# A change to a kernel

A Trainium2 kernel in Tile. Each change is traced through the code before it is run; then its result is given, and at the end why.

## The inputs

From the reference program:

~~~python
D_MODEL = 1024
BATCH = 1
SEQ = 256
DEPTH = 2
GRID_W = 64
CTX_LEN = 256
N_Q_HEADS = 8
N_KV_HEADS = 2
HEAD_DIM = 64
ATTN_WIDTH = N_Q_HEADS * HEAD_DIM
KV_WIDTH = N_KV_HEADS * HEAD_DIM
Q_BLOCK = 128
ROPE_THETA = 10000.0
POOL_WINDOWS = (2, 4, 8, 16)
N_POOL_GROUPS = 4
POOL_GROUP_DIM = 128
POOL_WIDTH = N_POOL_GROUPS * POOL_GROUP_DIM
MIX_IN_WIDTH = ATTN_WIDTH + 2 * KV_WIDTH + POOL_WIDTH
MIX_OUT_WIDTH = ATTN_WIDTH + POOL_WIDTH
CONV_WIDTH = D_MODEL
CONV_K = 3
N_EXPERTS = 16
EXPERT_FF = 1024
CAPACITY_FACTOR = 2
NORM_EPS = 1e-6
DEEPNORM_ALPHA = (2 * DEPTH) ** 0.25
DEEPNORM_BETA = (8 * DEPTH) ** -0.25
H_A = 8
NOPE = 64
ROPE_D = 32
V_A = 64
Q_LORA = 256
KV_LORA = 128
W_A = H_A * V_A
H_B = 8
HD_B = 64
W_B = H_B * HD_B
H_C = 8
HD_C = 64
W_C = H_C * HD_C
DECAY_LORA = 64
AAA_LORA = 64
MV_LORA = 32
SHIFT_COLS = 3 * W_C + DECAY_LORA + AAA_LORA
RWKV_DECAY_SCALE = 0.606531
GN_EPS = 64e-5
EPS = 1e-6
NEG_INF = -1e30
IN_COLS = sum(IN_SIZES)
def setup_inputs(seed=0):
    out = dict(first_inputs(seed))
    for name, value in second_inputs(seed + 1).items():
        if name != "x":
            out[name + "_2"] = value
    return out
def setup_inputs(seed=0):
    import zlib
    import numpy as np
    out = dict(_drawn_inputs(seed))
    spreads = {}
    factors = {'ctx': 8.0,
     'c_ctx': 3.175,
     'b_mod': 5.926,
     'q_norm_g': 8.0,
     'k_norm_g': 8.0,
     'pool_scale': 8.0,
     'mla_qa_g_2': 8.0,
     'mla_kva_g_2': 8.0,
     'mla_q_g_2': 8.0,
     'mla_knope_g_2': 8.0,
     'mla_krope_g_2': 8.0,
     'fox_q_g_2': 8.0,
     'fox_k_g_2': 8.0,
     'rwkv_k_k_2': 4.613,
     'rwkv_lnx_g_2': 6.202,
     'rwkv_lnx_b_2': 6.457}
    for name, (base, spread) in spreads.items():
        noise = np.random.default_rng([zlib.crc32(name.encode()), seed]).standard_normal(out[name].shape)
        drawn = base * np.exp(spread * noise) if base else spread * noise
        out[name] = __import__('jax').numpy.asarray(drawn.astype(out[name].dtype))
    for name, factor in factors.items():
        out[name] = (out[name] * factor).astype(out[name].dtype)
    return out
~~~

## The kernel

This version passes the check below. Parts that the changes do not touch are left out, as marked.

~~~python
import math
from contextlib import ExitStack
import numpy as np
import concourse.bass as bass
import concourse.tile as tile
from concourse import mybir
F32 = mybir.dt.float32
BF16 = mybir.dt.bfloat16
F32R = mybir.dt.float32r
U8 = mybir.dt.uint8
U32 = mybir.dt.uint32
AF = mybir.ActivationFunctionType
ALU = mybir.AluOpType
AX = mybir.AxisListType
PSUM = bass.MemoryType.PSUM
# ... lines 16 to 25 left out
def _col_list(i):
# ... lines 27 to 33 left out
    for l in range(2):
        for n in ("norm_g", "mla_qa_g", "mla_kva_g", "rwkv_mu", "rwkv_w0", "rwkv_a0",
                  "rwkv_k_k", "rwkv_k_a", "rwkv_r_k", "rwkv_lnx_g", "rwkv_lnx_b"):
            out.append((f"{n}{l}", _cols(i[n + "_2"][l])))
        for n in ("fox_q_g", "fox_k_g"):
            out.append((f"{n}{l}", _cols(np.tile(i[n + "_2"][l], 2))))
        bf = np.zeros((128, 1), np.float32)
        bf[32:40, 0] = i["fox_b_f_2"][l]
        out.append((f"fox_b_f{l}", bf))
    out.append(("rwkv_v0", _cols(i["rwkv_v0_2"][0])))
# ... lines 44 to 68 left out
def _consts():
    c = {}
    P = np.arange(128)
    ident = np.eye(128, dtype=np.float32)
    ones = np.ones((128, 128), np.float32)
    bones = (P[:, None] // 64 == P[None] // 64).astype(np.float32)
    selq = np.zeros((128, 4, 128), np.float32)
    for q in range(4):
        selq[32 * q, q] = 1.0
    selq = selq.reshape(128, 512)
    iota = np.broadcast_to(np.arange(256, dtype=np.float32), (128, 256))
    tokid = np.stack([P, P + 128], 1).astype(np.float32)
    m16 = (P[:, None] // 16 == P[None] // 16)
# ... lines 82 to 88 stand in the diff
        hsel[:64, j, 2 * j] = 1.0
# ... lines 90 to 96 stand in the diff
    inv = (np.float32(10000.0) ** (-np.arange(0, 32, 2, dtype=np.float32) / np.float32(32))).astype(np.float32)
    ang = np.concatenate([row[:, None] * inv, col[:, None] * inv], -1).astype(np.float32)
    cs, sn = np.cos(ang).astype(np.float32), np.sin(ang).astype(np.float32)
    cosi = np.repeat(cs, 2, axis=1)
    sini = np.stack([-sn, sn], -1).reshape(256, 64)
    lay = lambda t: t.reshape(2, 128, -1).transpose(1, 0, 2).reshape(128, -1)
    f1 += [("cosi", lay(cosi)), ("sini", lay(sini))]
    ang2 = (np.arange(256, dtype=np.float32)[:, None] * inv[None]).astype(np.float32)
    f2 += [("cos2", lay(np.cos(ang2).astype(np.float32))), ("sin2", lay(np.sin(ang2).astype(np.float32)))]
    c["cf"], c["cf1"], c["cf2"] = f, f1, f2
    t = np.arange(256)
    band = np.zeros((4, 256, 256), np.float32)
    for g, w in enumerate(POOL_WINDOWS):
        lo = np.maximum(t - w // 2, 0)
        hi = np.minimum(t + w // 2, 256)
        m = ((t[:, None] >= lo[None]) & (t[:, None] < hi[None])).astype(np.float32)
        band[g] = m / (hi - lo).astype(np.float32)[None] - np.eye(256, dtype=np.float32)
    c["band"] = np.ascontiguousarray(band.reshape(4, 2, 128, 256).transpose(2, 0, 1, 3).reshape(128, 2048))
    st = (P[:, None] < P[None]).astype(np.float32)
    inc = (P[:, None] <= P[None]).astype(np.float32)
# ... lines 117 to 119 left out
def _cat(n):
    return np.ascontiguousarray(np.concatenate([x for _, x in _C[n]], 1))
# ... lines 122 to 124 left out
def _prep(i):
# ... lines 126 to 129 left out
    a["ctxT"] = np.ascontiguousarray(i["ctx"][0].T)
# ... lines 131 to 136 left out
    a["pr"] = np.ascontiguousarray(np.broadcast_to(np.concatenate([rep[n] for n in sorted(_REPW)]), (128, _NREP)))
# ... lines 138 to 151 left out
class _K:
    def __init__(s, ctx, tc, I, out, dbg=None):
# ... lines 154 to 160 stand in the diff
        s.n += 1
        return f"{p}_{s.n}"
    def const(s, shape, dt=F32, name="k"):
        n = s.nm(name)
        return s.kp.tile(shape, dt, name=n, tag=n)
    def cload(s, n):
        w = sum(a.shape[1] for _, a in _C[n])
        t = s.const([128, w], name=n)
        s.nc.scalar.dma_start(t, s.I[n])
        o = 0
        for m, a in _C[n]:
# ... lines 172 to 185 stand in the diff
        s.nc.tensor.transpose(out, in_, s.ident)
    def tr2(s, out, in_, n):
        s.nc.tensor.transpose(out, in_, s.ident[:n, :n])
    def copy(s, out, in_, eng=None):
        if eng is None:
            s.flip ^= 1
            eng = "a" if s.flip else "v"
        if eng == "a":
            s.nc.scalar.copy(out, in_)
        elif eng == "v":
            s.nc.vector.tensor_copy(out, in_)
        else:
            s.nc.gpsimd.tensor_copy(out, in_)
    def aff(s, out, in_, sc, bi, eng=None):
        if eng is None:
# ... lines 201 to 211 left out
    def D(s, name, ap):
        if s.dbg is not None and name in s.dbg:
            s.nc.gpsimd.dma_start(s.dbg[name], ap)
    def col(s, n, a=0, b=None):
        o = _COLO[n]
        w = _COLW[n]
        return s.pc[:, o + a:o + (w if b is None else b)]
    def setup(s):
        nc, I = s.nc, s.I
        s.pc = s.const([128, _NCOL], name="pc")
        nc.scalar.dma_start(s.pc, I["pc"])
        s.cload("cf")
        s.prt = s.const([128, _NREP], name="prt")
        nc.scalar.dma_start(s.prt, I["pr"])
        s.mh = s.const([128, 1], name="mh")
# ... lines 227 to 229 left out
    def slot(s, name="wt"):
        return s.ring.tile([128, s.rw], F32, name=s.nm(name), tag="ring")
    def load_cols(s, src, c0, c1, name="wt"):
# ... lines 233 to 237 left out
    def load_rows(s, src, name="wt"):
# ... lines 239 to 253 left out
    def modcols(s, l, j, name):
# ... lines 255 to 260 left out
        for c in range(2 if l == 0 and j < 2 else 1):
            src = pt[:, :256].rearrange("p (i q r) -> p q i r", i=2, q=4)[:, :, :, 16 * c]
# ... lines 263 to 294 left out
        for tt in range(2):
# ... lines 296 to 302 left out
        for tt in range(2):
# ... lines 304 to 308 left out
        for (tt, hf), p in Y.items():
# ... lines 310 to 327 left out
    def fold(s, g, b, scale, shift):
        A = s.tiny(8, "fA")
        Bc = s.tiny(8, "fB")
        s.nc.vector.tensor_tensor(A, g, scale, op=ALU.mult)
# ... lines 332 to 345 left out
        for tt in range(2):
# ... lines 347 to 349 left out
    def block1(s):
        nc, I = s.nc, s.I
# ... lines 352 to 362 left out
        cT = s.w(8, "cT").rearrange("p (k t) -> p k t", k=8)
# ... lines 364 to 377 left out
        for l in range(2):
# ... lines 379 to 388 left out
            A, Bc = s.fold(s.col(f"ln_mix_g{l}"), s.col(f"ln_mix_b{l}"), m[l, 4][:, 0, :], m[l, 3][:, 0, :])
# ... lines 390 to 406 left out
    def qkrope(s, out, src, nh, g, rot):
        nc = s.nc
        sv = src.rearrange("p (h d) -> p h d", d=64)
        sq = s.w(2, "sq")[:, :nh * 64]
# ... lines 411 to 434 left out
    def mixer0(s, uT, ucT, m):
        nc, I = s.nc, s.I
# ... lines 437 to 466 left out
        for tt in range(2):
# ... lines 468 to 476 left out
        wp = s.load_cols(wi, 768, 1280)
        pn = s.w(4, "pn").rearrange("p (t d) -> p t d", t=2)
        for tt in range(2):
# ... lines 480 to 504 left out
        for j in range(4):
            PT = [s.w(4, "PT").rearrange("p (k t) -> p k t", k=4) for _ in range(2)]
            for tt in range(2):
                sp = [s.A("s") for _ in range(2)]
                P = [s.w(2, "P") for _ in range(2)]
# ... lines 510 to 525 left out
            po = s.B("po")
            for k in range(4):
                for g in range(2):
                    s.mm(po[64 * g:64 * g + 64, :256], V[:, k, 64 * g:64 * g + 64], PT[g][:, k, :], k == 0, k == 3,
                         tile_position=(0, 64 * g))
# ... lines 531 to 533 left out
        for tt in range(2):
# ... lines 535 to 541 left out
    def mixer1(s, xhat, m):
        nc, I = s.nc, s.I
        A, Bc = s.fold(s.col("ln_ffn_g0"), s.col("ln_ffn_b0"), m[1, 1][:, 0, :], m[1, 0][:, 0, :])
# ... lines 545 to 549 left out
        for hf in range(2):
            w = [s.load_cols(wc, 1024 * i + 512 * hf, 1024 * i + 512 * hf + 512) for i in (1, 2, 0)]
            for f4 in range(4):
                f = 4 * hf + f4
                pc = s.A("cv")
                pb = s.B("cvb")
# ... lines 556 to 579 left out
    def moe(s, l, xhat, A, Bc):
        nc, I = s.nc, s.I
# ... lines 582 to 586 left out
        for tt in range(2):
# ... lines 588 to 602 left out
        for tt in range(2):
# ... lines 604 to 622 left out
        for tt in range(2):
# ... lines 624 to 642 left out
        for e in range(16):
            ph = []
            for W in (I["w_exp_gate"], I["w_exp_up"]):
                p = s.B("gu")[:, :256]
                for hf in range(2):
                    w = s.load_rows(W[l, e, 512 * hf:512 * hf + 512, :])
                    for k in range(4):
                        for q in range(4):
                            s.mm(p[32 * q:32 * q + 32], xe2[hf][:, k, 32 * e:32 * e + 32],
                                 w[:, k, 256 * q:256 * q + 256], hf == 0 and k == 0, hf == 1 and k == 3,
                                 tile_position=(0, 32 * q))
                ph.append(p)
            sg = s.w(1, "sg")
            nc.scalar.activation(sg, ph[0], AF.Silu)
            nc.vector.tensor_tensor(sg, sg, ph[1], op=ALU.mult)
            pt = s.B("ht")
            for i in range(2):
                s.tr(pt[:, 128 * i:128 * i + 128], sg[:, 128 * i:128 * i + 128])
            hT = s.w(1, "hT").rearrange("p (i q c) -> p i q c", i=2, q=4)
            s.copy(hT.rearrange("p i q c -> p (i q c)"), pt[:, :256], "v")
            C = s.w(1, "C")
            nc.vector.tensor_scalar(C, s.iota, ig[:, e:e + 1], ig[:, 16 + e:17 + e], ALU.is_equal, ALU.mult)
            py = s.B("ye")[:, :256]
            for hf in range(2):
                w = s.load_rows(I["w_exp_down"][l, e, 512 * hf:512 * hf + 512, :])
                for k in range(4):
                    kt = 4 * hf + k
                    for q in range(4):
                        s.mm(py[32 * q:32 * q + 32], hT[:, kt % 2, kt // 2, :], w[:, k, 256 * q:256 * q + 256],
                             kt == 0, kt == 7, tile_position=(0, 32 * q))
            ye = s.w(1, "ye")
            s.copy(ye, py, "a")
            for tt in range(2):
                for q in range(4):
                    s.mm(F[q][:, 256 * tt:256 * tt + 256], C[32 * q:32 * q + 32, 128 * tt:128 * tt + 128],
                         ye[32 * q:32 * q + 32, :], e == 0 and tt == 0, e == 15, tile_position=(32 * q, 0),
                         skip_group_check=True)
        if s.dbg is not None and f"f{l}" in s.dbg:
            ft = s.w(8, "fdbg").rearrange("p (t d) -> p t d", t=2)
            for q in range(4):
                s.copy(ft[:, :, 256 * q:256 * q + 256], F[q].rearrange("p (t d) -> p t d", t=2))
            s.D(f"f{l}", ft)
        return s.y_moe(F), h
    def setup2(s):
        nc = s.nc
        s.imask = s.const([128, 512], U8, name="imask")
        imf = s.w(2, "imf")
        nc.scalar.dma_start(imf, s.I["imask"])
# ... lines 691 to 696 stand in the diff
        for l in range(2):
            t = s.const([128, 32], name="hb")
            for i, n in enumerate(("rwkv_w0", "rwkv_a0", "rwkv_v0")):
                if n == "rwkv_v0":
                    if l == 0:
                        continue
                    src = s.col(n)
                else:
                    src = s.col(f"{n}{l}")
                nc.vector.tensor_scalar_mul(t[:, 4 * i:4 * i + 4], src, 0.5)
            nc.vector.tensor_scalar(t[:, 12:16], s.col(f"rwkv_k_a{l}"), -1.0, 1.0, ALU.mult, ALU.add)
            nc.vector.tensor_scalar(t[:, 16:29], s.col(f"rwkv_mu{l}"), -1.0, 1.0, ALU.mult, ALU.add)
            s.hb.append(t)
# ... lines 710 to 720 stand in the diff
        hi = s.wp.tile([128, 1024], F32R, name=s.nm("wh"), tag="wh", bufs=s.wb["sp"])
        lo = s.wp.tile([128, 1024], F32R, name=s.nm("wl"), tag="wl", bufs=s.wb["sp"])
        hi = hi.rearrange("p (k n) -> p k n", n=n)
        lo = lo.rearrange("p (k n) -> p k n", n=n)
        s.split(src, hi, lo)
        return hi, lo
    def mm3(s, out, w, x, c0=0):
        wh, wl = w
# ... lines 729 to 735 left out
    def pairs(s, win, c0, n, hn):
        for c in range(0, n, 256):
            raw = s.load_cols(win, c0 + c, c0 + c + 256)
            p = s.A("pj")
            for i in range(2):
                s.mm3(p[:, 256 * i:256 * i + 256], s.split_w(raw[:, :, 128 * i:128 * i + 128]), hn)
# ... lines 742 to 748 stand in the diff
            t = s.w(1, "sxt")
            i = idx + j
            nc.gpsimd.tensor_scalar(t, b[:, j, 0:256], s.col(f"rwkv_mu{l}", i, i + 1), 1.0, ALU.mult, ALU.mult)
            nc.vector.scalar_tensor_tensor(out[:, j, :], b[:, j, 1:257], s.hb[l][:, 16 + i:17 + i], t,
                                           op0=ALU.mult, op1=ALU.add)
    def gate_T(s, win, c0, hn):
# ... lines 755 to 761 stand in the diff
        return u
    def o_parts(s):
        return [s.wp.tile([128, 4, 256], F32R, name=s.nm(n), tag=n, bufs=1) for n in ("oh", "ol")]
    def attn(s, prep, qT, kT, v, aug, scale, u):
        nc = s.nc
        oh, ol = s.o_parts()
        for g in range(2):
            po = s.B("po").rearrange("p (j t) -> p j t", j=2)
            for par in range(2):
                hs = [4 * g + par, 4 * g + par + 2]
                ppt = [s.B("ppt") for _ in range(2)]
                for h in hs:
                    if prep is not None:
                        prep(h)
                for tt in range(2):
                    n = 128 * (tt + 1)
                    sp = s.B("sp").rearrange("p (i k) -> p i k", i=2)
                    for i, h in enumerate(hs):
                        o = sp[:, i, :n]
                        s.mm(o, qT(h, tt), kT(h, n), True, False)
                        if aug is not None:
                            s.mm(o, *aug(h, tt, n), False, False)
                        s.mm(o[:, n - 128:n], s.identb, s.maskb, False, True)
                    mx = s.tiny(2, "mx")
                    sm = s.tiny(2, "sm")
                    P = s.wp.tile([128, 2, 256], F32, name=s.nm("P"), tag="P", bufs=2)
                    nc.vector.tensor_reduce(mx, sp[:, :, :n], axis=AX.X, op=ALU.max)
                    nc.vector.tensor_scalar_mul(mx, mx, -float(scale))
                    for i in range(2):
                        nc.scalar.activation(P[:, i, :n], sp[:, i, :n], AF.Exp, bias=mx[:, i:i + 1],
                                             scale=float(scale), accum_out=sm[:, i:i + 1])
                    nc.vector.reciprocal(sm, sm)
                    for i in range(2):
                        nc.gpsimd.tensor_scalar(P[:, i, :n], P[:, i, :n], sm[:, i:i + 1], 0.5, ALU.mult, ALU.mult)
                        if tt == 0:
                            s.tr(ppt[i][:, 0:128], P[:, i, 0:128])
                        else:
                            s.tr(ppt[i][:, 128:256], P[:, i, 0:128])
                            s.tr(ppt[i][:, 256:384], P[:, i, 128:256])
                for i, h in enumerate(hs):
                    PT = s.wp.tile([128, 384], F32, name=s.nm("PT"), tag="PT", bufs=2)
                    s.copy(PT, ppt[i][:, :384])
# ... lines 804 to 810 stand in the diff
    def merge(s, l, win, hn, b, o, mg):
# ... lines 812 to 818 stand in the diff
                raw = s.slot("wp").rearrange("p (k n) -> p k n", k=4)
                nc.sync.dma_start(raw, W[:, 512 * (q // 2):512 * (q // 2) + 512].rearrange("(k p) n -> p k n", p=128))
            w = s.split_w(raw[:, :, 256 * (q % 2):256 * (q % 2) + 256])
            p2 = s.A("pp")
# ... lines 823 to 830 left out
    def block2(s):
        nc, I = s.nc, s.I
        x = s.x2T
        s.nsp = 0
        for l in range(2):
            win = I["w_in_2"][l]
            pss = s.B("ss")
            sqs = []
            for k in range(8):
                sq = s.w(1, "sq")
                nc.scalar.activation(sq, x[:, k, :], AF.Square)
                sqs.append(sq)
            for tt in range(2):
                for k in range(8):
                    s.mm(pss[:, tt:tt + 1], sqs[k][:, 128 * tt:128 * tt + 128], s.ones[:, 0:1], k == 0, k == 7)
            r2 = s.tiny(2, "r2")
            s.rstd(r2, pss[:, 0:2], 2, 1 / 1024, EPS)
            dg = s.w(1, "dg").rearrange("p (t u) -> p t u", t=2)
            rs = s.B("rs")[:, :256]
            for tt in range(2):
                nc.vector.tensor_scalar_mul(dg[:, tt, :], s.ident, r2[:, tt:tt + 1])
                s.mm(rs[:, 128 * tt:128 * tt + 128], s.ones, dg[:, tt, :], True, True)
# ... lines 853 to 870 left out
            s.merge(l, win, hn, 0, oa, mg)
# ... lines 872 to 878 stand in the diff
            s.merge(l, win, hn, 2, oc, mg)
# ... lines 880 to 884 left out
            for q, p in s.pairs(I["w_out_2"][l], 0, 1024, (mh, mlo)):
                xv = x[:, 2 * q:2 * q + 2, :].rearrange("p j t -> p (j t)")
                nc.vector.tensor_tensor(xv, xv, p, op=ALU.add)
                if l == 1:
                    for tt in range(2):
                        po = s.B("xo")[:, :256]
                        for i in range(2):
                            s.tr(po[:, 128 * i:128 * i + 128], x[:, 2 * q + i, 128 * tt:128 * tt + 128])
                        o = s.w(1, "o")
                        s.copy(o, po)
                        nc.sync.dma_start(s.out[128 * tt:128 * tt + 128, 256 * q:256 * q + 256], o)
            s.D(f"xo{l}T", x)
    def rwkv_front(s, l, win, hn):
        nc, I = s.nc, s.I
        hb = s.hb[l]
        f = lambda t: t.rearrange("p j t -> p (j t)")
        wup = s.w(2, "wup")
        nc.scalar.dma_start(wup[0:64], I["rwkv_w_up_2"][l])
        nc.scalar.dma_start(wup[64:128], I["rwkv_a_up_2"][l])
        sl = s.slot("wl").rearrange("p (k n) -> p k n", k=8)
        nc.gpsimd.memset(sl[:, :, 168:256], 0.0)
        for a, b, c in ((0, 4520, 128), (128, 384, 32), (160, 2464, 8)):
            nc.sync.dma_start(sl[:, :, a:a + c], win[:, b:b + c].rearrange("(k p) n -> p k n", p=128))
        p = s.A("pl")
# ... lines 909 to 914 left out
        s.copy(kf, p[0:64, 256:512], "v")
        if l == 0:
            v = s.vf = s.const([128, 4, 256], name="vf")
# ... lines 918 to 921 left out
        if l == 1:
# ... lines 923 to 930 left out
            s.copy(vs, p, "v")
            for jj in range(2):
# ... lines 933 to 942 left out
                nc.vector.tensor_tensor(d, f(s.vf[:, 2 * jj:2 * jj + 2, :]), vv, op=ALU.subtract)
# ... lines 944 to 961 left out
        for jj in range(2):
            r, k, th, a, En, kk, sq, km = [fr[:, i, :] for i in range(8)]
            j2 = lambda t: t.rearrange("p (j t) -> p j t", j=2)
            _, p = next(rp)
            s.shiftmix(l, 2 * jj, p, j2(r))
            _, p = next(kp)
# ... lines 968 to 977 left out
            Lb = s.wp.tile([128, 4, 129], F32, name=s.nm("Lb"), tag="Lb", bufs=1)
# ... lines 979 to 997 left out
            nc.scalar.activation(sq, kk, AF.Square)
            p = s.B("pn")
            for c in range(2):
                for i in range(2):
                    j = 2 * jj + i
                    s.mm(p[:, 4 * c:4 * c + 4], sq[:, 256 * i + 128 * c:256 * i + 128 * c + 128],
                         s.hsel[:, 8 * j + 4 * jj:8 * j + 4 * jj + 4], i == 0, i == 1)
            iv = s.tiny(8, "iv")
# ... lines 1006 to 1008 left out
            for c in range(2):
# ... lines 1010 to 1012 left out
                for i in range(2):
                    s.tr(pi[:, 256 * i + 128 * c:256 * i + 128 * c + 128], ivb[:, 128 * i:128 * i + 128])
            nc.vector.tensor_tensor(kk, kk, pi, op=ALU.mult)
            for i in range(2):
                j = 2 * jj + i
                o = slice(256 * i, 256 * i + 256)
# ... lines 1019 to 1022 left out
            q = slice(4 * jj, 4 * jj + 4)
# ... lines 1024 to 1028 left out
            for i in range(2):
                j = 2 * jj + i
                o = slice(256 * i, 256 * i + 256)
                nc.vector.scalar_tensor_tensor(km[:, o], km[:, o], s.col(f"rwkv_r_k{l}", j, j + 1), r[:, o],
                                               op0=ALU.mult, op1=ALU.mult)
                s.mm(p[:, o], s.bones, km[:, o], True, True)
            nc.vector.tensor_tensor(f(bv[:, 2 * jj:2 * jj + 2, :]), p, f(v[:, 2 * jj:2 * jj + 2, :]), op=ALU.mult)
        return dict(kf=kf, KR=KR, BK=BK, bv=bv, vN=vN, sc=sc)
    def rwkv_core(s, l, R):
        nc = s.nc
        KR, BK, bv, vN, sc = R["KR"], R["BK"], R["bv"], R["vN"], R["sc"]
        yT = bv
# ... lines 1041 to 1060 stand in the diff
                s.mm(p[:, 256:512], BK[b0:b0 + 64, jc, 1, :], kr.rearrange("p x t -> p (x t)"), True, True)
# ... lines 1062 to 1069 stand in the diff
            zM = s.dp.tile([8, 8, 16, 16], F32, name=s.nm("zM"), tag="zM")
            for b in range(8):
# ... lines 1072 to 1078 stand in the diff
                nc.vector.tensor_tensor(t, M[:, 0:i, 0:i].rearrange("p j c -> p c j"),
                                        A16[:, i:i + 1, 0:i].to_broadcast([64, i, i]), op=ALU.mult)
                nc.vector.tensor_reduce(M[:, i, 0:i], t, axis=AX.X, op=ALU.add)
            nc.vector.tensor_copy(MT, M.rearrange("p t s -> p s t"))
            nc.scalar.dma_start(zM.rearrange("b h s t -> (b h) s t"), MT)
            for b in range(8):
                q = slice(16 * b, 16 * b + 16)
# ... lines 1086 to 1126 stand in the diff
                    s.mm(py[:, iv(i)], AT[:, h, 128:256], U[:, iv(i)], not c, False)
# ... lines 1128 to 1134 stand in the diff
                        s.mm(o, BN[:, 1, hv(h)], vN[:, 0, hv(h)], False, True, tile_position=(0, b0))
                    nc.vector.tensor_tensor(S[b0:b0 + 64], psn[b0:b0 + 64].rearrange("p (j v) -> p j v", j=4),
# ... lines 1137 to 1156 stand in the diff
            o = yT[:, :, 128 * c:128 * c + 128]
            nc.gpsimd.tensor_tensor(o, o, t.rearrange("p (j t) -> p j t", j=4), op=ALU.add)
        return yT
    def fox_front(s, l, win, hn, kf):
        nc = s.nc
        z = slice(32, 40)
        m = s.w(1, "fm")[z, :]
        e = s.w(1, "fe")[z, :]
        ff = s.w(1, "ff")[z, :]
        nc.vector.tensor_scalar(ff, kf[z, :], s.col(f"fox_b_f{l}")[z], None, ALU.add)
        nc.vector.scalar_tensor_tensor(e, ff, -1.0, ff, op0=ALU.mult, op1=ALU.min)
        nc.scalar.activation(e, e, AF.Exp)
        nc.scalar.activation(e, e, AF.Ln, bias=1.0)
# ... lines 1170 to 1189 stand in the diff
            for jj, p in s.pairs(win, c0, 512, hn):
                tv = t[:, 2 * jj:2 * jj + 2, :].rearrange("p j t -> p (j t)")
                nc.scalar.activation(tv, p, AF.Identity, scale=s.col(f"{n}{l}"))
                sq = s.w(2, "fsq")
                nc.scalar.activation(sq, p, AF.Square)
                ps = s.B("fs")
                for c in range(2):
                    for i in range(2):
                        j = 2 * jj + i
                        s.mm(ps[:, 4 * c:4 * c + 4], sq[:, 256 * i + 128 * c:256 * i + 128 * c + 128],
                             s.hsel[:, 8 * j + 4 * jj:8 * j + 4 * jj + 4], i == 0, i == 1)
                rs = s.tiny(8, "frs")
                s.rstd(rs, ps[:, 0:8], 8, 1 / 64, EPS)
                pr = s.B("fr")
                for c in range(2):
# ... lines 1205 to 1207 left out
                    for i in range(2):
                        s.tr(pr[:, 256 * i + 128 * c:256 * i + 128 * c + 128], rb[:, 128 * i:128 * i + 128])
                nc.vector.tensor_tensor(tv, tv, pr, op=ALU.mult)
            q.append(t)
        fv = s.f4("fv").rearrange("p (c f) -> p c f", c=2)
        for jj, p in s.pairs(win, 1952, 512, hn):
            t = s.w(2, "fvt")
            s.copy(t, p, "a")
            pv = s.B("fvp")
            for tt in range(2):
                for i in range(2):
# ... lines 1219 to 1229 stand in the diff
        cb = s.cos2[:, 16 * tt:16 * tt + 16].unsqueeze(1).to_broadcast([128, H, 16])
        sb = s.sin2[:, 16 * tt:16 * tt + 16].unsqueeze(1).to_broadcast([128, H, 16])
# ... lines 1232 to 1237 left out
        nc.gpsimd.tensor_tensor(tmp[3], x1, sb, op=ALU.mult)
        nc.vector.tensor_tensor(x1, tmp[0], tmp[1], op=ALU.subtract)
# ... lines 1240 to 1246 stand in the diff
        for i in range(3):
            if i == 2:
                p = s.A("pc")
# ... lines 1250 to 1252 left out
            nc.scalar.activation(cT[:, i, :], o, AF.Identity, scale=g)
            sq = s.w(1, "lsq")
            nc.scalar.activation(sq, o, AF.Square)
            for tt in range(2):
                s.mm(pr[:, 8 * i + tt:8 * i + tt + 1], sq[:, 128 * tt:128 * tt + 128], s.ones[:, 0:1], True, True)
        lr = s.tiny(4, "lr")
        l2 = s.tiny(4, "l2")
        t2 = s.tiny(2, "lt")
        nc.vector.tensor_copy(t2, pr[:, 0:2])
        nc.vector.tensor_tensor(lr[:, 0:2], t2, pr[:, 8:10], op=ALU.add)
        nc.vector.tensor_scalar(lr[:, 0:2], lr[:, 0:2], 1 / 256, EPS, ALU.mult, ALU.add)
        nc.vector.tensor_scalar(lr[:, 2:4], pr[:, 16:18], 1 / 128, EPS, ALU.mult, ALU.add)
# ... lines 1265 to 1268 left out
        for tt in range(2):
            s.tr2(pk[:, 32 * tt:32 * tt + 32], kf[0:32, 128 * tt:128 * tt + 128], 32)
        kq = s.tiny(2, "kq")
        junk = s.w(1, "junk")
        for tt in range(2):
            nc.scalar.activation(junk[:, :32], pk[:, 32 * tt:32 * tt + 32], AF.Square, accum_out=kq[:, tt:tt + 1])
        s.rstd(kq, kq, 2, 1 / 32, EPS)
        for tt in range(2):
# ... lines 1277 to 1279 left out
        qr = [s.f4("qr")[:, :768].rearrange("p (h d) -> p h d", h=8) for _ in range(2)]
        kb = [s.f4("kb")[:, :768].rearrange("p (h d) -> p h d", h=8) for _ in range(2)]
        mv = s.f4("mv").rearrange("p (t f) -> p t f", t=2)
        for hf in range(2):
# ... lines 1284 to 1287 left out
            h4 = slice(4 * hf, 4 * hf + 4)
            for tt in range(2):
                for x in range(2):
                    n, d = (384, 96) if x == 0 else (512, 64)
                    p = s.A("mq")[:, :n]
                    if x == 0:
                        for k in range(2):
                            s.mm(p, cT[:, k, 128 * tt:128 * tt + 128], wq[:, k, :], k == 0, k == 1)
                        pv = p.rearrange("p (h d) -> p h d", h=4)
                    else:
                        s.mm(p, cT[:, 2, 128 * tt:128 * tt + 128], wk, True, True)
# ... lines 1299 to 1302 left out
                    sq = s.w(2, "msq")[:, :4 * d].rearrange("p (h d) -> p h d", h=4)
                    nc.scalar.activation(sq, pv, AF.Square)
                    ss = s.tiny(4, "mss")
                    nc.vector.tensor_reduce(ss, sq, axis=AX.X, op=ALU.add)
# ... lines 1307 to 1313 left out
        for tt in range(2):
# ... lines 1315 to 1321 left out
        def prep(h):
            p = s.B("qkt")
            for x, t in enumerate((qr, kb)):
                for tt in range(2):
                    s.tr(p[:96, 256 * x + 128 * tt:256 * x + 128 * tt + 128], t[tt][:, h, :])
            qk[h] = s.wp.tile([128, 512], F32, name=s.nm("qk"), tag="qk", bufs=2)
            s.copy(qk[h][:96, :], p[:96, :])
        return (prep, lambda h, tt: qk[h][:96, 128 * tt:128 * tt + 128],
# ... lines 1330 to 1332 left out
def _body(tc, I, out, dbg=None, x2=None, only1=False):
    with ExitStack() as ctx:
# ... lines 1335 to 1343 stand in the diff
                k.block1()
        else:
            k.x2T = k.cp.tile([128, 8, 256], F32, name="x2T", tag="res")
# ... lines 1347 to 1356 stand in the diff
        k.block2()
_OUTS = [((256, 1024), "float32")]
def kernel(**inputs):
# ... lines 1360 to 1363 left out
    I = {n: nc.dram_tensor(n, a.shape, mybir.dt.from_np(a.dtype), kind="ExternalInput").ap()
# ... lines 1365 to 1369 left out
    return r.results[0]["out_0_dram"].reshape(1, 256, 1024)
~~~

## The check

Each version is built for the chip and then run in the instruction-level simulator with its race detector on. The run must end, and the outputs must be finite and agree with the reference within bounds. A version can fail by a data race, a semaphore race, a deadlock, NaN or inf, wrong values, a read of memory that it has not written, or a refusal by the build. The simulator fills memory that was never written with NaN and refuses most reads of bytes that still belong to an earlier tile. Tile gives a tile its slot at its first write; tiles of one tag take their slots in the order in which the code first writes them, while other ready work may be reordered; a deadlock over slots is found when the kernel is built. The race detector takes semaphore waits and drains, with what follows from them, as order. Queue order serves between TensorE's matmuls and transposes, except in the row-tile case below; on another engine it does not order a compute instruction's write after an earlier compute instruction's read, whatever the distance. It also counts as data races, when nothing orders them, two engines on one PSUM bank and 32-partition quadrant, reads included; two matmuls from different row tiles of one tiling mode into one bank and quadrant; and two Pool instructions in which different Q7 cores both read or both write the same 16 partitions, the cores being counted from each operand's start partition. A wait on an engine's compute instruction covers its earlier compute instructions. Most reads of SBUF or PSUM bytes last written under another tensor's name are refused, padding included.

## Change 1, to the kernel above

~~~diff
--- before.py
+++ after.py
@@ -82,7 +82,6 @@
     low = P[None] < P[:, None]
     o16 = (~m16 & low).astype(np.float32)
     cmask = np.where(P[None] <= P[:, None], 0.0, NEG).astype(np.float32)
-    id16 = np.broadcast_to(np.eye(16, dtype=np.float32).reshape(256), (128, 256))
     f = [("ident", ident), ("ones", ones)]
     hsel = np.zeros((128, 4, 8), np.float32)
     for j in range(4):
@@ -90,7 +89,7 @@
         hsel[64:, j, 2 * j + 1] = 1.0
     hsel = hsel.reshape(128, 32)
     f1 = [("selq", selq), ("iota", iota), ("tokid", tokid)]
-    f2 = [("bones", bones), ("o16", o16), ("cmask", cmask), ("hsel", hsel), ("id16", id16)]
+    f2 = [("bones", bones), ("o16", o16), ("cmask", cmask), ("hsel", hsel)]
     rows = 4
     row = np.repeat(np.arange(rows, dtype=np.float32), 64)
     col = np.tile(np.arange(64, dtype=np.float32), rows)
@@ -154,7 +153,6 @@
         s.ctx, s.tc, s.nc, s.I, s.out, s.dbg = ctx, tc, tc.nc, I, out, dbg
         s.cp = ctx.enter_context(tc.tile_pool(name="cp", bufs=1))
         s.kp = s.cp
-        s.ps = ctx.enter_context(tc.tile_pool(name="ps", bufs=4, space=PSUM))
         s.n = 0
         s.flip = 0
     def nm(s, p):
@@ -172,14 +170,18 @@
             setattr(s, m, t[:, o:o + a.shape[1]])
             o += a.shape[1]
     def A(s, name="pa"):
-        return s.ps.tile([128, 512], F32, name=s.nm(name), tag="A")
+        return s.ps.tile([128, 512], F32, name=s.nm(name), tag="A", bufs=s.pb["A"])
     def B(s, name="pb"):
-        return s.ps.tile([128, 512], F32, name=s.nm(name), tag="B")
+        return s.ps.tile([128, 512], F32, name=s.nm(name), tag="B", bufs=s.pb["B"])
     def w(s, kb, name="w", dt=F32, shape=None):
         t = s.wp.tile([128, kb * 256], dt, name=s.nm(name), tag=f"w{kb}", bufs=s.wb[kb])
         return t
+    def R(s, name="pr"):
+        return s.ps.tile([128, 512], F32, name=s.nm(name), tag="R", bufs=s.pb["R"])
+    def x(s, tag, n, bufs, dt=F32):
+        return s.wp.tile([128, n], dt, name=s.nm(tag), tag=tag, bufs=bufs)
     def tiny(s, n, name="t"):
-        return s.wp.tile([128, 32], F32, name=s.nm(name), tag="tiny", bufs=s.wb["t"])[:, :n]
+        return s.wp.tile([128, 16], F32, name=s.nm(name), tag="tiny", bufs=s.wb["t"])[:, :n]
     def mm(s, out, lhsT, rhs, st, sp, **kw):
         s.nc.tensor.matmul(out, lhsT=lhsT, rhs=rhs, start=st, stop=sp, **kw)
     def tr(s, out, in_):
@@ -691,6 +693,8 @@
         nc.gpsimd.tensor_copy(s.imask, imf)
         s.identb = s.const([128, 128], BF16, name="identb")
         s.maskb = s.const([128, 128], BF16, name="maskb")
+        s.onesr = s.const([128, 128], F32R, name="onesr")
+        nc.vector.tensor_copy(s.onesr, s.ones)
         nc.gpsimd.tensor_copy(s.identb, s.ident)
         nc.gpsimd.tensor_copy(s.maskb, s.cmask)
         s.hb = []
@@ -710,11 +714,7 @@
     def f4(s, name):
         return s.wp.tile([128, 1024], F32, name=s.nm(name), tag="f4", bufs=s.wb["f4"])
     def split(s, src, hi, lo):
-        s.nsp += 1
-        if s.nsp % 4 == 3:
-            s.nc.gpsimd.tensor_copy(hi, src)
-        else:
-            s.nc.scalar.copy(hi, src)
+        s.nc.scalar.copy(hi, src)
         s.nc.vector.tensor_tensor(lo, src, hi.bitcast(F32), op=ALU.subtract)
     def split_w(s, src):
         K, n = src.shape[1], src.shape[2]
@@ -742,7 +742,7 @@
             yield c // 256, p
     def shiftmix(s, l, idx, p, out, n=2):
         nc = s.nc
-        b = s.wp.tile([128, 2, 257], F32, name=s.nm("sx"), tag="sx", bufs=2)
+        b = s.wp.tile([128, 2, 257], F32, name=s.nm("sx"), tag="sx", bufs=1)
         nc.gpsimd.memset(b[:, :n, 0:1], 0.0)
         nc.scalar.copy(b[:, :n, 1:257], p[:, :256 * n].rearrange("p (j t) -> p j t", j=n))
         for j in range(n):
@@ -755,7 +755,7 @@
         nc = s.nc
         u = s.wp.tile([128, 4, 256], F32, name=s.nm("ug"), tag="ug", bufs=1)
         for j, p in s.pairs(win, c0, 512, hn):
-            t = s.w(2, "gt")
+            t = s.x("sg", 512, 2)
             nc.scalar.activation(t, p, AF.Tanh, scale=0.5)
             nc.vector.scalar_tensor_tensor(u[:, 2 * j:2 * j + 2, :].rearrange("p j t -> p (j t)"), t, 1.0, p,
                                            op0=ALU.add, op1=ALU.mult)
@@ -804,7 +804,7 @@
                     o = po[64 * par:64 * par + 64, i, :]
                     s.mm(o, v(h, 0), PT[:, 0:256], True, False, tile_position=(0, 64 * par))
                     s.mm(o[:, 128:256], v(h, 1), PT[:, 256:384], False, True, tile_position=(0, 64 * par))
-            t = s.w(2, "ot").rearrange("p (j t) -> p j t", j=2)
+            t = s.x("ot", 512, 1).rearrange("p (j t) -> p j t", j=2)
             nc.vector.tensor_tensor(t, po, u[:, 2 * g:2 * g + 2, :], op=ALU.mult)
             s.split(t, oh[:, 2 * g:2 * g + 2, :], ol[:, 2 * g:2 * g + 2, :])
         return oh, ol
@@ -812,7 +812,7 @@
         nc = s.nc
         W = s.I[("w_pa_2", "w_pb_2", "w_pc_2")[b]][l]
         for q, p in s.pairs(win, 5160 + 1024 * b, 1024, hn):
-            t = s.w(2, "sg")
+            t = s.x("sg", 512, 2)
             nc.scalar.activation(t, p, AF.Tanh, scale=0.5)
             nc.gpsimd.tensor_scalar(t, t, 0.5, 0.5, ALU.mult, ALU.add)
             if q % 2 == 0:
@@ -872,7 +872,7 @@
             u = s.gate_T(win, 4648, hn)
             oc = s.o_parts()
             for g in range(2):
-                t = s.w(2, "ot").rearrange("p (j t) -> p j t", j=2)
+                t = s.x("ot", 512, 1).rearrange("p (j t) -> p j t", j=2)
                 nc.vector.scalar_tensor_tensor(t, yT[:, 2 * g:2 * g + 2, :], 0.5, u[:, 2 * g:2 * g + 2, :],
                                                op0=ALU.mult, op1=ALU.mult)
                 s.split(t, oc[0][:, 2 * g:2 * g + 2, :], oc[1][:, 2 * g:2 * g + 2, :])
@@ -1041,20 +1041,20 @@
         S = s.wp.tile([128, 4, 64], F32, name=s.nm("S"), tag="S", bufs=1)
         BN = s.w(4, "BN").rearrange("p (x f) -> p x f", x=2)
         for x in range(2):
-            p = s.B("bn")
+            p = s.R("bn")
             for j in range(4):
                 s.tr(p[:, 128 * j:128 * j + 128], BK[:, 2 * j, x, :])
             s.copy(BN[:, x, :], p)
         hv = lambda h: slice(64 * h, 64 * h + 64)
         iv = lambda i: slice(64 * i, 64 * i + 64)
-        dq = [nc.scalar, nc.gpsimd]
+        dq = [nc.scalar, nc.sync]
         for c in range(2):
             AT = s.wp.tile([128, 8, 512], F32, name=s.nm("AT"), tag="w16", bufs=1)
             nc.gpsimd.memset(AT, 0.0)
             for h in range(8):
                 b0 = 64 * (h % 2)
                 jc = 2 * (h // 2) + c
-                p = s.B("at")
+                p = s.R("at")
                 kr = KR[b0:b0 + 64, jc]
                 s.mm(p[:, 0:128], kr[:, 0, :], BK[b0:b0 + 64, jc, 0, :], True, True)
                 s.mm(p[:, 128:256], BK[b0:b0 + 64, jc, 0, :], kr[:, 1, :], True, True)
@@ -1062,8 +1062,8 @@
                 nc.vector.copy_predicated(AT[:, h, :], s.imask, p)
             A16 = s.wp.tile([64, 16, 16], F32, name=s.nm("A16"), tag="A16", bufs=1)
             M = s.wp.tile([64, 16, 16], F32, name=s.nm("M"), tag="M", bufs=1)
-            MT = s.w(1, "MT")[:64].rearrange("p (a b) -> p a b", a=16)
-            tm = s.w(1, "tm")[:64]
+            MT = s.x("r1", 256, 4)[:64].rearrange("p (a b) -> p a b", a=16)
+            tm = s.x("r1", 256, 4)[:64]
             M16 = s.w(4, "M16").rearrange("p (h t) -> p h t", h=8)
             nc.gpsimd.memset(M16, 0.0)
             zA = s.dp.tile([8, 8, 16, 16], F32, name=s.nm("zA"), tag="zA")
@@ -1072,7 +1072,8 @@
                 q = slice(16 * b, 16 * b + 16)
                 dq[b % 2].dma_start(zA[b].rearrange("h t s -> t h s"), AT[q, :, q])
             nc.scalar.dma_start(A16, zA.rearrange("b h t s -> (b h) t s"))
-            nc.vector.tensor_copy(M.rearrange("p a b -> p (a b)"), s.id16[:64])
+            nc.gpsimd.memset(M, 0.0)
+            nc.gpsimd.memset(M.rearrange("p a b -> p (a b)")[:, ::17], 1.0)
             nc.vector.tensor_scalar_mul(A16, A16, -1.0)
             for i in range(1, 16):
                 t = tm[:, :i * i].rearrange("p (c j) -> p c j", c=i)
@@ -1086,41 +1087,41 @@
                 dq[b % 2].dma_start(M16[q, :, q], zM[b].rearrange("h s t -> s h t"))
             nc.gpsimd.tensor_tensor(AT[:, :, 0:128], AT[:, :, 0:128], s.o16.unsqueeze(1).to_broadcast([128, 8, 128]),
                                     op=ALU.mult)
-            NT = s.w(4, "NT").rearrange("p (h t) -> p h t", h=8)
+            NT = AT[:, :, 0:128]
             for g in range(2):
-                p = s.B("nt")
+                p = s.R("nt")
                 for i in range(4):
                     h = 4 * g + i
                     s.mm(p[:, 128 * i:128 * i + 128], AT[:, h, 0:128], M16[:, h, :], True, True)
-                s.copy(NT[:, 4 * g:4 * g + 4, :].rearrange("p h t -> p (h t)"), p, "a")
-            y = s.w(2, "y")
+                s.copy(NT[:, 4 * g:4 * g + 4, :], p.rearrange("p (h t) -> p h t", h=4), "a")
+            y = s.x("ry", 512, 1)
             yv = y.rearrange("p (j par v) -> p par j v", par=2, v=64)
             for par in range(2):
                 hs = [par, par + 2, par + 4, par + 6]
                 b0 = 64 * par
-                px = s.B("px")[:, :256]
+                px = s.R("px")[:, :256]
                 for i, h in enumerate(hs):
                     if c:
                         s.mm(px[:, iv(i)], KR[b0:b0 + 64, 2 * i + c, 0, :], S[b0:b0 + 64, i, :], True, False)
                     s.mm(px[:, iv(i)], AT[:, h, 256:384], vN[:, c, hv(h)], not c, True)
-                X = s.w(1, "X")
+                X = s.x("r1", 256, 4)
                 s.copy(X, px, "a")
-                pm = s.B("pm")[:, :256]
+                pm = s.R("pm")[:, :256]
                 for i, h in enumerate(hs):
                     s.mm(pm[:, iv(i)], M16[:, h, :], X[:, iv(i)], True, True)
-                MX = s.w(1, "MX")
+                MX = s.x("r1", 256, 4)
                 s.copy(MX, pm, "v")
                 U = MX
                 for it in range(7):
-                    pu = s.B("pu")[:, :256]
+                    pu = s.R("pu")[:, :256]
                     for i, h in enumerate(hs):
                         s.mm(pu[:, iv(i)], NT[:, h, :], U[:, iv(i)], True, True)
-                    U = s.w(1, "U")
+                    U = s.x("r1", 256, 4)
                     if it < 6:
                         nc.vector.tensor_tensor(U, MX, pu, op=ALU.subtract)
                     else:
                         nc.vector.tensor_tensor(U, pu, MX, op=ALU.subtract)
-                py = s.B("py")[:, :256]
+                py = s.R("py")[:, :256]
                 for i, h in enumerate(hs):
                     if c:
                         s.mm(py[:, iv(i)], KR[b0:b0 + 64, 2 * i + c, 1, :], S[b0:b0 + 64, i, :], True, False)
@@ -1128,7 +1129,7 @@
                     s.mm(py[:, iv(i)], AT[:, h, 384:512], vN[:, c, hv(h)], False, True)
                 s.copy(yv[:, par], py.rearrange("p (j v) -> p j v", j=4), "a")
                 if c == 0:
-                    psn = s.B("psn")[:, :256]
+                    psn = s.R("psn")[:, :256]
                     for i, h in enumerate(hs):
                         o = psn[b0:b0 + 64, iv(i)]
                         s.mm(o, BN[:, 0, hv(h)], U[:, iv(i)], True, False, tile_position=(0, b0))
@@ -1137,20 +1138,20 @@
                                             sc[b0:b0 + 64].unsqueeze(2).to_broadcast([64, 4, 64]), op=ALU.mult)
             s.D(f"yr{l}{c}", y)
             y8 = y.rearrange("p (h v) -> p h v", h=8)
-            mu = s.tiny(8, "mu")
+            mu = s.x("rt", 8, 2)
             nc.vector.tensor_reduce(mu, y8, axis=AX.X, op=ALU.add)
             nc.vector.tensor_scalar_mul(mu, mu, 1 / 64)
             nc.vector.tensor_tensor(y8, y8, mu.unsqueeze(2).to_broadcast([128, 8, 64]), op=ALU.subtract)
-            sq = s.w(2, "gsq")
+            sq = s.x("rg", 512, 1)
             nc.scalar.activation(sq, y, AF.Square)
-            va = s.tiny(8, "va")
+            va = s.x("rt", 8, 2)
             nc.vector.tensor_reduce(va, sq.rearrange("p (h v) -> p h v", h=8), axis=AX.X, op=ALU.add)
             s.rstd(va, va, 8, 1 / 64, GN_EPS)
             nc.vector.tensor_tensor(y8, y8, va.unsqueeze(2).to_broadcast([128, 8, 64]), op=ALU.mult)
-            p = s.B("yt")
+            p = s.R("yt")
             for j in range(4):
                 s.tr(p[:, 128 * j:128 * j + 128], y[:, 128 * j:128 * j + 128])
-            t = s.w(2, "ya")
+            t = s.x("rg", 512, 1)
             for j in range(4):
                 s.aff(t[:, 128 * j:128 * j + 128], p[:, 128 * j:128 * j + 128], s.col(f"rwkv_lnx_g{l}", j, j + 1),
                       s.col(f"rwkv_lnx_b{l}", j, j + 1), "a")
@@ -1170,20 +1171,14 @@
         nc.vector.tensor_scalar(m, ff, 0.0, None, ALU.min)
         nc.vector.tensor_tensor_scan(ff, m, e, 0.0, ALU.add, ALU.subtract)
         cr = s.wp.tile([128, 4, 256], F32R, name=s.nm("cr"), tag="oh", bufs=1)
-        nc.vector.tensor_scalar_mul(m, ff, 8.0)
         nc.vector.tensor_scalar_mul(e, ff, -8.0)
-        for i, t in enumerate((m, e)):
-            nc.vector.tensor_copy(cr[z, 2 * i, :], t)
-            nc.vector.tensor_tensor(cr[z, 2 * i + 1, :], t, cr[z, 2 * i, :].bitcast(F32), op=ALU.subtract)
-        AQ = s.wp.tile([128, 4, 256], F32R, name=s.nm("AQ"), tag="f4", bufs=s.wb["f4"])
+        nc.vector.tensor_copy(cr[z, 0, :], e)
+        nc.vector.tensor_tensor(cr[z, 1, :], e, cr[z, 0, :].bitcast(F32), op=ALU.subtract)
         AK = s.wp.tile([128, 4, 256], F32R, name=s.nm("AK"), tag="f4", bufs=s.wb["f4"])
-        for t in (AQ, AK):
-            nc.gpsimd.memset(t.bitcast(F32), 1.0)
         for par in range(2):
             for i in range(2):
                 a = 64 * par + i
-                nc.scalar.dma_start(AQ[a:a + 1].bitcast(F32), cr[32 + par:40:2, i, :].bitcast(F32))
-                nc.scalar.dma_start(AK[a + 2:a + 3].bitcast(F32), cr[32 + par:40:2, 2 + i, :].bitcast(F32))
+                nc.scalar.dma_start(AK[a:a + 1].bitcast(F32), cr[32 + par:40:2, i, :].bitcast(F32))
         q = []
         for x, (n, c0) in enumerate((("fox_q_g", 928), ("fox_k_g", 1440))):
             t = s.f4("fqk").rearrange("p (j t) -> p j t", j=4)
@@ -1219,11 +1214,11 @@
                     s.tr(pv[:, 256 * tt + 128 * i:256 * tt + 128 * i + 128], t[:, 256 * i + 128 * tt:256 * i + 128 * tt + 128])
             s.copy(fv[:, :, 256 * jj:256 * jj + 256], pv.rearrange("p (c f) -> p c f", c=2))
         b = lambda h: slice(64 * (h % 2), 64 * (h % 2) + 64)
-        b4 = lambda h: slice(64 * (h % 2), 64 * (h % 2) + 4)
+        b2 = lambda h: slice(64 * (h % 2), 64 * (h % 2) + 2)
         return (None, lambda h, tt: q[0][b(h), h // 2, 128 * tt:128 * tt + 128],
                 lambda h, n: q[1][b(h), h // 2, 0:n],
                 lambda h, kt: fv[:, kt, 64 * h:64 * h + 64],
-                lambda h, tt, n: (AQ[b4(h), h // 2, 128 * tt:128 * tt + 128], AK[b4(h), h // 2, 0:n]),
+                lambda h, tt, n: (s.onesr[b2(h)], AK[b2(h), h // 2, 0:n]),
                 0.125)
     def rope2(s, x, tt, H):
         nc = s.nc
@@ -1240,7 +1235,7 @@
         nc.vector.tensor_tensor(x2, tmp[2], tmp[3], op=ALU.add)
     def mla_front(s, l, win, hn, kf):
         nc, I = s.nc, s.I
-        cT = s.f4("cT").rearrange("p (i t) -> p i t", i=4)
+        cT = s.wp.tile([128, 3, 256], F32, name=s.nm("cT"), tag="cT", bufs=1)
         pr = s.B("lat")
         raws = [s.load_cols(win, 0, 256), s.load_cols(win, 256, 384)]
         p = s.A("pc")
@@ -1335,9 +1330,11 @@
         k = _K(ctx, tc, I, out, dbg)
         k.setup()
         k.rw = 4096
+        k.pb = {"A": 4, "B": 4, "R": 0}
         if x2 is None:
             with ExitStack() as c1:
                 k.ring = c1.enter_context(tc.tile_pool(name="ring", bufs=6))
+                k.ps = c1.enter_context(tc.tile_pool(name="ps1", bufs=1, space=PSUM))
                 k.wp = k.kp = c1.enter_context(tc.tile_pool(name="wp", bufs=1))
                 k.cload("cf1")
                 k.wb = {1: 8, 2: 5, 4: 4, 8: 5, "t": 8}
@@ -1347,10 +1344,12 @@
             tc.nc.sync.dma_start(k.x2T, I[x2])
         if only1:
             return
+        k.pb = {"A": 2, "B": 3, "R": 3}
+        k.ps = ctx.enter_context(tc.tile_pool(name="ps2", bufs=1, space=PSUM))
         k.ring = ctx.enter_context(tc.tile_pool(name="ring2", bufs=2))
         k.rw = 2048
         k.wp = k.kp = ctx.enter_context(tc.tile_pool(name="wp2", bufs=1))
-        k.wb = {1: 8, 2: 4, 4: 5, 8: 2, "t": 16, "f4": 6, "sp": 2}
+        k.wb = {1: 6, 2: 3, 4: 4, 8: 2, "t": 16, "f4": 5, "sp": 2}
         k.dp = ctx.enter_context(tc.tile_pool(name="dp", bufs=2, space=bass.MemoryType.DRAM))
         k.cload("cf2")
         k.setup2()
~~~

### Trace

**Step 1. The hunks in order.**
- `id16` leaves the constants.
- Pool `ps` (4 bufs for tags A and B) leaves `__init__`. A and B now take `bufs=s.pb[...]`. New tag R (PSUM) and helper `x` for SBUF tags. `tiny` shrinks from 32 to 16 columns.
- `onesr` (F32R, [128,128]) is added in `setup2`.
- `split` always uses ScalarE for `hi`. `sx` goes to 1 buf.
- Gate and merge scratch move to tag `sg` (2), `ot` becomes its own tag (1).
- `rwkv_core`: PSUM to R; `dq` is scalar and sync; MT, tm, X, MX, U on `r1` (4); identity in `M` by two memsets; `NT` is a view of AT; `ry`, `rg`, `rt` are new.
- `fox_front`: AQ is gone, AK holds two rows per parity, and the aug lhsT is `onesr`.
- `cT` gets its own tag with 3 planes.
- `_body`: pools `ps1` (A 4, B 4) and `ps2` (A 2, B 3, R 3); `wb` becomes `{1: 6, 2: 3, 4: 4, 8: 2, "t": 16, "f4": 5, "sp": 2}`.

**Step 2. PSUM pools.** A [128,512] F32 tile is 2 KiB per partition, one bank. `ps1` holds 4+4 = 8 banks and is entered on `c1`, which closes before `ps2` opens with 2+3+3 = 8. The eight banks are enough in either phase. `setup` runs before any `k.ps` exists; its printed lines call neither A nor B, and lines 227 to 229 are left out.

**Step 3. `onesr` and AK.** `nc.vector.tensor_copy(s.onesr, s.ones)` writes all of `onesr` before use. The aug product uses rows `b2(h)`: 64·par and 64·par+1. For each par and i, `AK[a:a + 1]` with a = 64·par+i is filled from `cr[32 + par:40:2, i, :]`, four heads by 256. So the rows read, 0, 1, 64 and 65, are all written, and the removed memset of 1.0 is not missed. The sum gives −8·c of the key; the dropped query term is constant along each softmax row, so the maximum subtraction cancels it. Values agree.

**Step 4. `M` as identity.** `M` is [64,16,16], flat 256. The stride 17 from 0 names 0, 17, ..., 255, sixteen places, the diagonal. Both memsets run on Pool, each core on the same partitions in both, and Tile orders the overlapping writes. The later VectorE reads are of written bytes.

**Step 5. `NT` over AT.** Does the copy destroy an operand still to be read? For g=0 the matmuls read `AT[:, h, 0:128]` for h = 0..3, and the copy then writes heads 0..3 only. For g=1 heads 4..7. The DMAs to `zA` read the diagonal blocks before the Pool multiply by `o16`, in code order, which Tile's tracking keeps. Later reads of AT use columns 128 to 511, and `NT[:, h, :]` is the wanted product. Closed by `s.copy(NT[:, 4 * g:4 * g + 4, :], ...)`.

**Step 6. `r1` with four slots.** First writes: tm, MT, then X, MX, U1..U7 per par. MX lives until U7. At U_k the live tiles are MX, U_{k−1} and the new one, at most three, with X gone after `pm`. Slots come from a free pool, so four suffice. `rt` (mu, va) and `rg` (sq, then t) also fit: sq is consumed by the reduce before t is first written.

**Step 7. Tag B with three slots, in `attn`.** Does any moment need four? `po`, the two `ppt` and `sp` all come from `s.B`, now three buffers.

Trip g=0, par=0. `sp` for tt=0 takes slot 0. After the two exps it is releasable. `ppt[0]` takes 1, `ppt[1]` takes 2. `sp` for tt=1 takes slot 0 again. After its exps and the transposes into `ppt`, the copies to PT free the `ppt` tiles, and `po` gets a slot at its first matmul. Three are enough here.

Trip g=0, par=1. `po` is still held: its rows for `par` 1 are yet to be written, and its reader `nc.vector.tensor_tensor(t, po, u[...])` stands after both par trips. `sp` for tt=0 takes the second slot and `ppt[0]` the third; `ppt[1]` takes the slot of the finished `sp`. Now `po`, `ppt[0]`, `ppt[1]` hold all three. `sp` for tt=1 needs a slot for its first matmul. `ppt[i]` is released only after `s.copy(PT, ppt[i][:, :384])`, which reads columns 128:384 that the tt=1 transposes write from P, which the exp of this very `sp` makes. `po` is released only after matmuls that read PT. The cycle is closed.

Could `po`'s first write come later? It stands in the par=0 trip, before the par=1 `sp` of the same tag, and first writes of a tag keep code order. With four buffers the par=1 trip just fits; with three it does not.

**Step 8. Tag `w1` with six slots, in `block2`.** `for k in range(8)` writes eight `sq` tiles from `s.w(1, "sq")`, whose count is now `wb[1]` = 6. All are read in `for tt in range(2): for k in range(8)`. Tile k=6 needs a slot; `sqs[0]` is released after the matmul tt=1, k=0. That matmul follows tt=0, k=7 on the same PSUM bank, `pss`, which needs `sqs[7]`. If TensorE order is kept in that bank, the seventh square waits for its own consumers, and this stands at l=0, earlier in the program than `attn`.

If the scheduler were to move tt=1, k=0 forward instead, its start flag would clear the bank's written bits. The Trainium skill's PSUM page says a start clears the whole 2 KiB bank on the quadrants written, so the open tt=0 sum would then be overwritten. That way out does not lead to right results either, and step 7 needs no such assumption.

**Step 9. Remaining places.** `ot` with one buffer serialises g=0 and g=1 through `split`, whose readers finish first. `sx` with one buffer: the tile is consumed inside the call. `cT` uses planes 0, 1, 2 only, which matches three. `tiny` at 16 columns covers the widest printed request, 8. `dq` on sync only changes the queue. None of these stops.

**Step 10. Weighing.** Two slot shortages stand, each forming a cycle: eight live squares on six `w1` slots, and four live B tiles on three banks in `attn` at par=1, tt=1. The second holds on every schedule that keeps the first-write order of a tag; the first is met earlier. Both are found while the kernel is being built, before any value exists. The forecast is a deadlock over slots.

Verdict before the run: it deadlocks (chance of passing: 3 in 100).

### Result

The version deadlocked.

~~~text
DeadlockException: Deadlock detected!
Tile sx_916_6523 (needed by I-6524, InstMemset from kernel.py::746) is waiting for a slot of tag 'sx' of pool 'wp2' (bufs=1); all of that tag's slots are held by sx_906_6454.
Tile Lb_985_6967 (needed by I-6970, InstMemset from kernel.py::981) is waiting for a slot of tag 'Lb' of pool 'wp2' (bufs=1); all of that tag's slots are held by Lb_956_6765.
Tile M_1072_7383 (needed by I-7399, InstMemset from kernel.py::1075) is waiting for a slot of tag 'M' of pool 'wp2' (bufs=1); all of that tag's slots are held by M_1008_7079.
Tile sq_883_6325 (needed by I-6326, InstActivation from kernel.py::841) is waiting for a slot of tag 'w1' of pool 'wp2' (bufs=6); all of that tag's slots are held by sq_877_6313, sq_878_6315, sq_879_6317, sq_880_6319, sq_881_6321, sq_882_6323.
Tile wh_912_6467 (needed by I-6469, InstTensorCopy from kernel.py::717) is waiting for a slot of tag 'wh' of pool 'wp2' (bufs=2); all of that tag's slots are held by wh_901_6397, wh_903_6425.
Tile wt_936_6618 (needed by I-6619, InstDMACopy from kernel.py::238) is waiting for a slot of tag 'ring' of pool 'ring2' (bufs=2); all of that tag's slots are held by wt_910_6464, wt_919_6532.
If the tiles on a line above must be live at the same time, raise bufs= for their tag or give some of them another tag.
  line 1366, in kernel: with tile.TileContext(nc) as tc:
~~~

## Trying a fix

Step 8 found the named fault: sq_883 waits on tag 'w1' (bufs=6), held by sq_877 to sq_882; the other waits stand in later code. Step 7's shortage of B tiles is not in the message but needs mending too: B=3, where `attn` holds four.

~~~diff
--- before.py
+++ after.py
@@ -836,12 +836,10 @@
             win = I["w_in_2"][l]
             pss = s.B("ss")
-            sqs = []
             for k in range(8):
                 sq = s.w(1, "sq")
                 nc.scalar.activation(sq, x[:, k, :], AF.Square)
-                sqs.append(sq)
-            for tt in range(2):
-                for k in range(8):
-                    s.mm(pss[:, tt:tt + 1], sqs[k][:, 128 * tt:128 * tt + 128], s.ones[:, 0:1], k == 0, k == 7)
+                for tt in range(2):
+                    s.mm(pss[:, tt:tt + 1], sq[:, 128 * tt:128 * tt + 128], s.ones[:, 0:1],
+                         k == 0 and tt == 0, k == 7, skip_group_check=True)
             r2 = s.tiny(2, "r2")
             s.rstd(r2, pss[:, 0:2], 2, 1 / 1024, EPS)
@@ -1345,5 +1343,5 @@
         if only1:
             return
-        k.pb = {"A": 2, "B": 3, "R": 3}
+        k.pb = {"A": 2, "B": 4, "R": 2}
         k.ps = ctx.enter_context(tc.tile_pool(name="ps2", bufs=1, space=PSUM))
         k.ring = ctx.enter_context(tc.tile_pool(name="ring2", bufs=2))
~~~

Each square is released after its two matmuls, so six slots suffice with no added SBUF. One start on `pss` clears the bank; column 1 then overwrites first and adds later, as in `moe`. Four B banks hold `po`, both `ppt` and `sp`; the core's R tiles are consumed one after another, so two suffice, and the total stays eight. The risk is a hidden shortage in left-out lines, likely of A, `w2` or SBUF space. Chance of passing: 76 in 100.

The patched version deadlocked.

~~~text
DeadlockException: Deadlock detected!
Tile Lb_1699_11298 (needed by I-11301, InstMemset from kernel.py::979) is waiting for a slot of tag 'Lb' of pool 'wp2' (bufs=1); all of that tag's slots are held by Lb_1670_11096.
Tile M_1786_11714 (needed by I-11730, InstMemset from kernel.py::1073) is waiting for a slot of tag 'M' of pool 'wp2' (bufs=1); all of that tag's slots are held by M_1722_11410.
Tile vm_1638_10916 (needed by I-10917, InstTensorTensor from kernel.py::941) is waiting for a slot of tag 'w2' of pool 'wp2' (bufs=3); all of that tag's slots are held by nu_1637_10910, vu_1633_10900, wup_1603_10686.
Tile AT_1712_11367 (needed by I-11368, InstMemset from kernel.py::1051) is waiting for a slot of tag 'w16' of pool 'wp2' (bufs=1); all of that tag's slots are held by fr_1649_10948.
[cut]
~~~

### A second try, on top of the first

The run shows that the first fault is gone and another one that it hid now shows: no 'w1' or 'sx' line is printed, though the message is cut. vm_1638, at I-10917 (`tensor_tensor(d, ...)` under `if l == 1:`), needs a fourth 'w2' slot; nu_1637, vu_1633 and wup_1603 hold all three. The change cut `wb[2]` from 4 to 3. `wup` is loaded early in `rwkv_front`; its last reads, likely in left-out lines of the same function, stand behind the subtraction. The Lb, M and AT waits follow from that stop. Layer 0's 'w2' tiles came earlier and passed. A repair can hold `wup` elsewhere without more SBUF. Tag 'rg' has the same 512 columns and is used only in `rwkv_core`, after the front. Restoring `wb[2]` would cost 2 KiB.

~~~diff
--- before.py
+++ after.py
@@ -897,5 +897,5 @@
         hb = s.hb[l]
         f = lambda t: t.rearrange("p j t -> p (j t)")
-        wup = s.w(2, "wup")
+        wup = s.x("rg", 512, 1)
         nc.scalar.dma_start(wup[0:64], I["rwkv_w_up_2"][l])
         nc.scalar.dma_start(wup[64:128], I["rwkv_a_up_2"][l])
~~~

With `wup` on 'rg', the three 'w2' slots serve vu, nu and vm, the share that the four old slots left beside `wup`. `rg` is free in the front: the earlier layer's last use precedes it, and the core's first use follows the last read of `wup`. Tag sizes and SBUF total stay as they were. What is left is a shortage later in layer 1, or a space or value fault that the deadlocks hid. Chance of passing: 80 in 100.

The patched version passed the check.

The run confirms that both printed deadlocks are gone and the values hold; it was not run on a chip. The patch cures the fault. One R bank goes to B, so the core keeps two, and layer 1's `wup` load now waits for layer 0's last `rg` tile. No run tested the bank hunk alone. That the last reads of `wup` stand in left-out lines of `rwkv_front` was a guess. The printed lines show no further place to mend.

## Why change 1 failed

A slot is free only after its tile's last access. In the passing kernel eight `w1` slots matched the eight squares. The patch reads each square for both halves at once, so fewer suffice.

The start flag of the first matmul clears the written bits of the `pss` bank. Column 1's first product therefore overwrites, and its later ones add, as `moe` already does with F.

The second fault has the same rule. Four `w2` slots once let the `l == 1` branch of `rwkv_front` hold a scratch tile beside three live ones, and the change left three slots. Layer 0 skips that branch, so its pass proved nothing for it. Moving the weights to `rg` gives the branch back its fourth place.

On a chip. The build stops while the instructions are being ordered, so no program exists and nothing reaches a chip.

The trace in hindsight. The forecast was right. Step 8 decided it: eight live squares on six slots, met first, at the seventh square.

The result bears out step 8's condition "If TensorE order is kept": tt=1, k=0 did not run ahead of tt=0, k=7.

Step 7's fault is in no message, and B=3 was not run with the squares mended. Recounted, it stands by the code: at par=1, tt=1, `po`, `ppt[0]` and `ppt[1]` fill B's three slots while `sp` needs a fourth. The patched version has four B banks; 2+4+2 = 8.

Step 10 counted two shortages, and the first try brought out a third, on `w2` at layer 1. The fourth tile, `vm`, is first written in a printed line, and the allocation of `wup` is printed, but the allocations of `vu`, `nu` and `vm` stand in left-out lines. Step 1 listed the new `wb`, yet no step weighed `wb[2]` going from 4 to 3. Step 2 leaned on left-out setup lines.

To carry over. When a change lowers a tag's buffer count, count at each first write of that tag the tiles already written whose last access must wait, through data, through slots, through a tag's order of first writes or through order on an engine, for the new tile. These and the new tile must fit in the slots. Tiles written before a loop or a branch and read after it count too. Look above all where a list of tiles is re-read by a second pass, or where a branch runs in one layer only.
